# A change to a kernel

A Trainium2 kernel in raw Bass. Each change is traced through the code before it is run; then its result is given, and at the end why.

## The inputs

From the reference program:

~~~python
D_MODEL = 2048
BATCH = 1
SEQ = 256
DEPTH = 2
EPS = 1e-6
POOL_WINDOWS = (2, 4, 8, 16)
POOL_GROUPS = len(POOL_WINDOWS)
POOL_WIDTH = D_MODEL // 2
POOL_GC = POOL_WIDTH // POOL_GROUPS
DSA_HEADS = 16
DSA_HEAD_DIM = 64
DSA_WIDTH = DSA_HEADS * DSA_HEAD_DIM
IDX_HEADS = 16
IDX_DIM = 64
DSA_MAX_TOPK = 256
Q_BLOCK = 128
SWA_Q_HEADS = 32
SWA_KV_HEADS = 4
SWA_HEAD_DIM = 64
SWA_WIDTH = SWA_Q_HEADS * SWA_HEAD_DIM
WINDOW = 128
NUM_BUCKETS = 32
MAX_DISTANCE = 1024
BIAS_HEADS = 32
EVEN_SPLITS = (POOL_WIDTH, POOL_WIDTH,
               DSA_WIDTH, DSA_HEAD_DIM, DSA_HEAD_DIM,
               DSA_WIDTH,
               IDX_HEADS * IDX_DIM, IDX_DIM, IDX_HEADS)
EVEN_IN = sum(EVEN_SPLITS)
EVEN_OUT_IN = POOL_WIDTH + DSA_WIDTH
ODD_SPLITS = (SWA_WIDTH, SWA_KV_HEADS * SWA_HEAD_DIM, SWA_KV_HEADS * SWA_HEAD_DIM, SWA_WIDTH)
ODD_IN = sum(ODD_SPLITS)
DEPTH_2 = 1
N_HEADS = 8
HEAD_DIM = 128
ATTN_W = N_HEADS * HEAD_DIM
MOBA_BLOCK = 256
MOBA_TOPK = 3
LRU_CONV = 4
def setup_inputs(seed=0):
    out = dict(first_inputs(seed))
    for name, value in second_inputs(seed + 1).items():
        if name != "x":
            out[name + "_2"] = value
    return out
def setup_inputs(seed=0):
    import zlib
    import numpy as np
    out = dict(_drawn_inputs(seed))
    spreads = {}
    factors = {'even_norm': 2.721,
     'even_pool_scale': 5.976,
     'even_q_gain': 8.0,
     'even_k_gain': 8.0,
     'odd_norm': 8.0,
     'odd_q_gain': 8.0,
     'odd_k_gain': 8.0,
     'odd_sinks': 8.775,
     'norm_mix_g_2': 12.13,
     'gate_b_2': 30.915,
     'rel_table_2': 200.0,
     'lru_ba_2': 200.0,
     'lru_bx_2': 200.0,
     'norm_mlp_g_2': 110.139,
     'final_g_2': 21.78,
     'lru_conv_b_2': 64.0,
     'lru_lambda_2': 26.472,
     'w_attn_o_2': 7.786,
     'lru_conv_w_2': 8.0,
     'lru_wa_2': 8.0,
     'lru_wx_2': 8.0,
     'w_lru_o_2': 8.0}
    for name, (base, spread) in spreads.items():
        noise = np.random.default_rng([zlib.crc32(name.encode()), seed]).standard_normal(out[name].shape)
        drawn = base * np.exp(spread * noise) if base else spread * noise
        out[name] = jnp.asarray(drawn.astype(out[name].dtype))
    for name, factor in factors.items():
        out[name] = (out[name] * factor).astype(out[name].dtype)
    return out
~~~

## The kernel

This version passes the check below. Parts that the changes do not touch are left out, as marked.

~~~python
import math
from contextlib import ExitStack, contextmanager
import numpy as np
import concourse.bass as bass
from concourse import mybir
F32 = mybir.dt.float32
F32R = mybir.dt.float32r
ALU = mybir.AluOpType
ACT = mybir.ActivationFunctionType
AX_X = mybir.AxisListType.X
P = 128
T = 256
D = 2048
NT = D // P
HALF = NT // 2
# ... lines 16 to 18 left out
SUB = 1024
AHEAD = 4
RING = 8
# ... lines 22 to 49 left out
WIDE = 512
ROUNDS = D // WIDE
LAST_SUBS = 4
WARM = 18
SMALL = {}
# ... lines 55 to 61 left out
class Count:
    def __init__(self, sem):
        self.sem, self.base, self.i, self.step = sem, 0, None, 0
    @property
    def value(self):
        return self.base if self.i is None else self.i * self.step + self.base
    def add(self, n=1):
        self.base += n
        return self.value
@contextmanager
def loop(eng, n, steps):
    starts = [c.base for c, _ in steps]
# ... lines 74 to 77 left out
    for (c, step), start in zip(steps, starts):
        assert c.base == start + step, (c.sem, c.base - start, step)
        c.base, c.i = start + n * step, None
class Attention:
# ... lines 82 to 96 left out
    def n_flushes(self, u):
        return sum(last for *_, last in self.units[:u])
# ... lines 99 to 104 left out
    def place(self, u, kt):
        chunk, qt, _ = self.units[u]
# ... lines 107 to 113 left out
    def high_at(self, u):
        last = u == len(self.units) - 1
        return self.gate_at(u) + (0 if last or (self.heads, u) in ((SWA_HEADS, 5), (SWA_HEADS, 9)) else 1)
# ... lines 117 to 124 left out
BEFORE = {}
# ... lines 126 to 131 left out
def build(nc, x_in, w_in, small_in_dram, tables_in, onehot_in, const_in, final_in, gate_in, out):
    n_subs = w_in.shape[0]
# ... lines 134 to 140 left out
    def view(name, shape, offset, dt=F32):
        return nc.alloc_sbuf_tensor_at(name, shape, dt, offset=offset)
    with ExitStack() as ctx:
        def sem(name):
            return ctx.enter_context(nc.semaphore(name))
        X = fixed("X", [P, NT, T])
        ring_at = place[0]
        RAW = fixed("RAW", [P, RING, SUB])
        WL = view("WL", [P, RING, SUB], ring_at, F32R)
        WH = fixed("WH", [P, AHEAD, SUB], F32R)
# ... lines 151 to 154 left out
        G2 = fixed("G2", [P, NT, 2, T], F32R)
        GH, GL = G2[:, :, 0, :], G2[:, :, 1, :]
        s_at = place[0]
        S = fixed("S", [P, 8 * HALF, T])
        small = fixed("small", [P, N_SMALL])
        ident = fixed("ident", [P, P])
        ones = fixed("ones", [P, P])
# ... lines 162 to 177 left out
        q_var = fixed("q_var", [P, 2, 16])
        gg = fixed("gg", [P, 2])
        def unit(k):
            return s_at + 4 * UNIT * k
# ... lines 182 to 210 left out
        XC2 = view("XC2", [P, HALF, 2, T], gunit(2), F32R)
        XCH, XCL = XC2[:, :, 0, :], XC2[:, :, 1, :]
# ... lines 213 to 215 left out
        LRU_M = S[:, 24:32, :]
        XC = S[:, 56:64, :]
        SP8 = view("SP8", [P, 8, HALF], rq_at)
        MIX = view("MIX", [P, 2, D], s_at)
# ... lines 220 to 225 stand in the diff
        GAIN = view("GAIN", [P, D], s_at + 4 * 48 * T)
        Y = view("Y", [P, 2, D], s_at + 4 * 16 * T)
        SQ_OUT = view("SQ_OUT", [P, 2 * ROUNDS, WIDE], h_at)
        PART = view("PART", [P, 2, ROUNDS], s_at + 4 * 12 * T)
        LAST_RS = view("LAST_RS", [P, 2, 4], s_at + 4 * 13 * T)
# ... lines 231 to 238 left out
        def gate_sums(gate, n):
            if gate == 0:
                return LOG[:, n // 2, (n % 2) * T:(n % 2 + 1) * T]
            return OP[:, (n % 2) * T:(n % 2 + 1) * T] if n >= 2 else PT[:, 2 * n:2 * n + 2, :].rearrange("p b q -> p (b q)")
        def halves_of(block):
            return GP[:, block % 2].rearrange("p (n h) t -> p n h t", h=2)
        raw_full = [sem(f"raw_full{k}") for k in range(RING)]
        hi_ready, lo_ready, subs_used = sem("hi_ready"), sem("lo_ready"), sem("subs_used")
        highs_used = sem("highs_used")
        psum_free, lo_taken = sem("psum_free"), sem("lo_taken")
        consts_in = sem("consts_in")
        first_left = sem("first_left")
        gain_in, small_in, sq0_ready = sem("gain_in"), sem("small_in"), sem("sq0_ready")
        x_in_sem = [sem(f"x_in{k}") for k in range(4)]
        hh_ready, hl_ready = sem("hh_ready"), sem("hl_ready")
        gh_ready, gl_ready = sem("gh_ready"), sem("gl_ready")
        sq_ready, ssq_done = sem("sq_ready"), sem("ssq_done")
        var_ready, std_ready = sem("var_ready"), sem("std_ready")
        gate_ready = sem("gate_ready")
        dve_step, pool_step, act_step = sem("dve_step"), sem("pool_step"), sem("act_step")
        consts_set = sem("consts_set")
        rows_done, rows_copied, rows_stored = sem("rows_done"), sem("rows_copied"), sem("rows_stored")
        bias_in = [sem("bias_in0"), sem("bias_in1")]
        idx_ready, idx_free, relu_used = sem("idx_ready"), sem("idx_free"), sem("relu_used")
        score_ready, score_causal = sem("score_ready"), sem("score_causal")
        log_ready, log_free = sem("log_ready"), sem("log_free")
        max_ready, p_ready = sem("max_ready"), sem("p_ready")
# ... lines 266 to 271 stand in the diff
        gate_b_in = [sem(f"gate_b_in{k}") for k in range(3)]
        q2_squared, q2_summed, q2_taken = sem("q2_squared"), sem("q2_summed"), sem("q2_taken")
        silu1, silu2, kv_head_ready = sem("silu1"), sem("silu2"), sem("kv_head_ready")
        once = {n: sem(n) for n in (
# ... lines 276 to 283 left out
        def _(sp):
            for k in range(AHEAD):
                sp.dma_start(X[:, 4 * k:4 * k + 4, :], x_in[:, 4 * k:4 * k + 4, :]).then_inc(x_in_sem[k], 16)
                sp.dma_start(RAW[:, k, :], w_in[k]).then_inc(raw_full[k], 16)
            for k in range(AHEAD, RING):
                sp.dma_start(RAW[:, k, :], w_in[k]).then_inc(raw_full[k], 16)
            with sp.Fori(1, n_subs // RING) as i:
                for k in range(RING):
                    sp.wait_ge(subs_used, RING * i + (k + 1 - RING))
                    sp.dma_start(RAW[:, k, :], w_in[RING * i + k]).then_inc(raw_full[k], 16)
# ... lines 294 to 301 left out
        def _(pe):
            sub, blk = Count(subs_used), Count(psum_free)
            pt_free = [None]
            def three(o, wh, wl, r2, start, stop):
                pe.matmul(o, wh, r2[:, 0, :], start=start, stop=False, skip_group_check=True)
                high = pe.matmul(o, wh, r2[:, 1, :], start=False, stop=False, skip_group_check=True)
                return high, pe.matmul(o, wl, r2[:, 0, :], start=False, stop=stop, skip_group_check=True)
            def by_halves(o, w, r, start, stop):
                for m in range(2):
# ... lines 311 to 319 stand in the diff
                elif blk.base >= 2:
                    pe.wait_ge(psum_free, blk.value - 1)
                blk.add()
                return blk.base - 1
            def gemm(R2, nkt=NT, k0=0, ready=None, tiles=None, tick=None, after={}, order=range(NT)):
                ps = halves_of(open_block())
                for group in [(j,) for j in range(nkt // 4)] if ready or tiles is not None else [range(nkt // 4)]:
                    for i, j in enumerate(group):
                        if ready is not None:
                            done, before, step = ready
                            pe.wait_ge(done, before + step * (j + 1))
                        pe.wait_ge(hi_ready, sub.value + i + 1)
                        wh = WH[:, (sub.base + i) % AHEAD].rearrange("p (k n) -> p k n", k=4)
                        for k in range(4):
                            if tiles is not None:
                                pe.wait_ge(hl_ready, tiles + 4 * j + k + 1)
                            for n in range(2):
                                mm = pe.matmul(ps[:, n], wh[:, k, n * P:(n + 1) * P], R2[:, k0 + order[4 * j + k]],
                                               start=(j == 0 and k == 0), stop=False, skip_group_check=True)
                        mm.then_inc(highs_used, 1)
# ... lines 340 to 346 stand in the diff
                                               R2[:, k0 + order[4 * j + k], 0, :], start=False,
                                               stop=(4 * j + k == nkt - 1), skip_group_check=True)
                        mm.then_inc(subs_used, 1)
                        sub.add()
                        if j in after:
# ... lines 352 to 358 stand in the diff
                                     start=start, stop=stop, skip_group_check=True)
                def highs(slot, j, h, k):
# ... lines 361 to 368 stand in the diff
                for j in range(n - LAST_SUBS if last else n):
                    if first is not None:
                        pe.wait_ge(gl_ready, first + j)
                    pe.wait_ge(hi_ready, sub.value + 1)
                    for k in range(2):
                        if tiles is not None:
                            pe.wait_ge(hl_ready, tiles + 2 * j + k + 1)
# ... lines 376 to 382 stand in the diff
                    sub.add()
                    if j in after:
                        after[j]()
# ... lines 386 to 393 stand in the diff
                            if h:
                                mm.then_inc(subs_used, 1)
                        if h == 0:
                            mm.then_inc(half_done, 1)
            def gemm_two(R2, tiles, waits, tick):
                places, n = [], 0
                for b, group in ((0, (0, 1)), (1, (0, 1)), (0, (2,)), (1, (2,)), (0, (3,)), (1, (3,))):
# ... lines 401 to 403 left out
                    for i, j in enumerate(group):
                        if b == 0:
                            pe.wait_ge(gl_ready, waits[j])
                        pe.wait_ge(hi_ready, sub.value + i + 1)
                        wh = WH[:, (sub.base + i) % AHEAD].rearrange("p (k n) -> p k n", k=4)
                        for k in range(4):
                            for m in range(2):
                                mm = pe.matmul(ps[:, m], wh[:, k, m * P:(m + 1) * P], R2[:, tiles[4 * j + k]],
                                               start=(j == 0 and k == 0), stop=False, skip_group_check=True)
                        mm.then_inc(highs_used, 1)
# ... lines 414 to 420 stand in the diff
                                               R2[:, tiles[4 * j + k], 0, :], start=False,
                                               stop=(j == 3 and k == 3), skip_group_check=True)
                        mm.then_inc(subs_used, 1)
                        sub.add()
            def gemm_pair(R2, tiles, waits, tick):
                halves, n = [], 0
                for b, pairs in ((0, range(6)), (1, range(6)), (0, (6, 7)), (1, (6, 7))):
                    if pairs[0] == 0:
                        halves.append(GP[:, open_block() % 2])
                    for j in pairs:
                        if b == 0 and j % 2 == 0:
# ... lines 432 to 438 stand in the diff
                                c = slice(m * P, (m + 1) * P)
                                high, mm = three(halves[b][:, m], wh[:, k, c], wl[:, k, c], R2[:, kt],
                                                 start=(j == 0 and k == 0 and m % 2 == 0), stop=(j == 7 and k == 1))
                        high.then_inc(highs_used, 1)
                        mm.then_inc(subs_used, 1)
                        sub.add()
                        tick(n)
                        n += 1
            def gemms(n, R2):
                with loop(pe, n, [(sub, 4 * AHEAD), (blk, 4)]):
                    for _ in range(4):
                        gemm(R2)
            def ssq(n):
                pe.wait_ge(sq_ready, n + 1)
                for k in range(1 if n else 2):
                    mm = pe.matmul(OP[:, 0:T], ones[:, :], SQACC[:, k, :], start=(k == 0), stop=(n > 0 or k == 1))
# ... lines 455 to 463 left out
            def attend(a, tick, q_of, k_of, v_of):
                u0, bank0, pk0, f0, _ = BEFORE[a]
                L = LBUF[a]
                for u, d, flush in reversed(a.due(tick)):
                    chunk, qt, _ = a.units[u]
# ... lines 469 to 480 left out
                for u, d, flush in reversed(a.due(tick)):
                    chunk, qt, _ = a.units[u]
# ... lines 483 to 506 left out
                for u, d, _ in reversed(a.due(tick)):
# ... lines 508 to 519 left out
            for _ in range(WARM):
                pe.matmul(OP[:, 0:P], ones[:, :], ones[:, :], start=True, stop=True)
            gemm(H2, tiles=0)
# ... lines 523 to 539 left out
            def tick1(n):
# ... lines 541 to 547 left out
                if n == 7:
                    pe.wait_ge(once["ksq1"], 1)
                    pe.wait_ge(rows_copied, 1)
                    pe.matmul(LOG[:, 0, 0:T], ones[0:HD, :], KSQ1[0:HD, :], start=True, stop=True)\
# ... lines 552 to 568 left out
                       lambda h, kt: V1[:, kt, HD:2 * HD])
            for b in range(20):
                gemm(H2, tick=lambda j: tick1(4 * b + j))
            for half in range(2):
                ps = GP[:, open_block() % 2]
# ... lines 574 to 580 stand in the diff
                            c = slice(n * P, (n + 1) * P)
                            kt = 4 * half + 2 * g + k
                            high, mm = three(ps[:, 2 * g + n], wh[:, g, k, c], wl[:, g, k, c], G2[:, kt],
                                       start=(k == 0 and n == 0), stop=(k == 1))
                high.then_inc(highs_used, 1)
                mm.then_inc(subs_used, 1)
                sub.add()
                tick1(L1_POOL + half)
            gemm_two(G2, L1_OUT_TILES, (2, 4, 5, 6), lambda n: tick1(L1_POOL + 2 + n))
            for _ in range(2):
                gemm(G2, order=L1_OUT_TILES)
            gemms(1, G2)
            gemm(H2, tiles=16)
            ssq(1)
            gemm(H2)
            def tick2(n):
# ... lines 597 to 599 left out
                if n == 4:
                    pe.wait_ge(once["ksq2"], 1)
                    pe.wait_ge(log_free, BEFORE[SWA][1])
                    for a in range(2):
                        r = slice(HD * a, HD * a + HD)
                        mm = pe.matmul(LOG[r, 0, :].rearrange("p (a t) -> p a t", a=2), ones[r, 0:HD],
# ... lines 606 to 625 left out
            gemm_pair(G2, range(NT), (8, 10, 12, 14), lambda n: tick2(64 + n))
            gemms(1, G2)
            by_token(H2, tiles=32, after={3: lambda: ssq(2)})
            by_token(H2)
# ... lines 630 to 635 left out
            def lru_gates(half):
                if half == 0:
                    pe.wait_ge(once["xc_lo"], 1)
                    pe.wait_ge(log_free, BEFORE[MOBA][1] + MOBA.n_banks(4))
                    pe.wait_ge(*pt_free[0])
                else:
                    pe.wait_ge(once["lru_taken"], 1)
                slot, low = take_sub()
# ... lines 644 to 650 stand in the diff
                sub.add()
            for b in range(20):
                gemm(H2, tick=lambda j: tick3(4 * b + j))
                if 4 * b + 4 in (L3_GATES, L3_GATES + 8):
                    lru_gates((4 * b + 4 - L3_GATES) // 8)
            for B2, k0, ready in ((G2, 0, (gl_ready, 18)), (G2, HALF, (gl_ready, 19))):
                with loop(pe, 2, [(sub, 3 * RING), (blk, 4)]):
                    for _ in range(2):
                        by_token(H2)
                        pe.wait_ge(*ready)
                        by_token(B2, 4, k0)
# ... lines 662 to 664 left out
            for q in range(ROUNDS):
                by_token(H2, after={3 + 2 * h: lambda h=h: turn_mix(q - 1, h) for h in range(2)} if q else {})
                pe.wait_ge(once["sc_lo1"], 1)
                by_token(SC2, 4)
            gemm(G2, ready=(gl_ready, 19, 2), after={h: lambda h=h: turn_mix(3, h) for h in range(2)})
            for b in range(3):
                gemm(G2)
            gemms(1, G2)
            gemm(H2, tiles=48)
# ... lines 674 to 677 left out
            turn(0)
            for n in range(1, 8):
                gemm(H2)
                turn(n)
# ... lines 682 to 698 stand in the diff
                    if sub.i is not None or sub.base >= AHEAD:
# ... lines 700 to 705 stand in the diff
            def block_splits(tick=None, subs=4):
                if tick:
                    for j in range(2):
                        tick(j)
# ... lines 710 to 715 left out
            def leave_low(subs):
                act.wait_ge(subs_used, used.add(subs))
                if blk.base:
                    act.wait_ge(psum_free, blk.value)
                blk.add()
                act.activation(LO[:, :, :], halves_of(blk.base - 1)[:, :, 1, :], ACT.Copy).then_inc(lo_taken, 1)
# ... lines 722 to 730 left out
            def h_hi(gain, t0, n, ready):
                act.wait_ge(*ready)
                for k in range(n):
                    act.activation(HH[:, bass.ds(t0 + k, 1), :], X[:, bass.ds(t0 + k, 1), :], ACT.Copy,
                                   scale=small[:, bass.ds(t0 + (SMALL[gain] + k), 1)]).then_inc(hh_ready, 1)
            def two_residual_blocks(gain, tick):
                splits(8, tick)
                for t0, subs, more in ((0, 7, 1), (2, 1, 3)):
                    used.add(subs)
                    blk.add()
                    h_hi(gain, t0, 2, (psum_free, blk.value))
# ... lines 742 to 744 left out
                h_hi(gain, 4, 2, (psum_free, blk.value))
                for t0 in range(6, NT, 2):
                    wide_splits(4)
                    h_hi(gain, t0, 2, (psum_free, blk.value))
            def paired_residual_blocks(gain, tick):
                wide_splits(14, tick)
                first = (psum_free, blk.value)
                splits(1)
                h_hi(gain, 0, 4, first)
# ... lines 754 to 756 left out
                second = (psum_free, blk.value)
# ... lines 758 to 762 left out
                h_hi(gain, 8, 2, (psum_free, blk.value))
                for t0 in (10, 12, 14):
                    wide_splits(4)
                    h_hi(gain, t0, 2, (psum_free, blk.value))
            def mix_hi(q, h):
                act.wait_ge(mix_turned, 2 * q + h + 1)
                act.activation(GH[:, 4 * q:4 * q + 4, h * P:(h + 1) * P], PT[:, :, :], ACT.Copy).then_inc(gh_ready, 1)
            def residual_blocks(gain):
                for b in range(8):
                    wide_splits(4, lambda j: mix_hi(3, j) if b == 0 and j < 2 else None)
                    h_hi(gain, 2 * b, 2, (psum_free, blk.value))
            def attend(a, tick):
                u0, _, pk0, f0, v0 = BEFORE[a]
# ... lines 776 to 778 left out
                for u, d, flush, chunk, qt, fl in due:
                    if d == 3:
# ... lines 781 to 783 left out
                        if a is SWA:
# ... lines 785 to 790 left out
                for u, d, flush, chunk, qt, fl in due:
                    if d == 5:
                        nk, c = P * (qt + 1), 4 * (chunk % a.per)
                        act.wait_ge(sums_ready, u0 + u + 1)
                        for h in range(4):
                            ins = act.activation(L[:, u % 2, h, 0:nk], L[:, u % 2, h, 0:nk], ACT.Copy,
                                                 scale=r_sums[:, c + h:c + h + 1])
                        ins.then_inc(p_scaled, 1)
                for u, d, flush, chunk, qt, fl in due:
                    turned = d - a.turn_at(u)
                    if turned in range(len(a.packs(u))):
# ... lines 802 to 809 left out
                        act.activation(pts[:, place, :].rearrange("p (b q) -> p b q", b=4), PT[:, :, :],
                                       ACT.Copy).then_inc(pt_taken, 1)
                    if flush == 1:
# ... lines 813 to 815 left out
                        act.activation(TF[:, :], OP[:, :], ACT.Copy).then_inc(ot_taken, 1)
                for u, d, flush, chunk, qt, fl in due:
                    if flush == a.high_at(u):
                        t0 = 4 * (a.n_flushes(u) // 2) + (HALF if a is DSA else 0)
                        act.wait_ge(ot_taken if a is MOBA else gated, fl + 1)
                        act.activation(GH[:, t0:t0 + 4, qt * P:(qt + 1) * P],
                                       TF[:, :].rearrange("p (b q) -> p b q", b=4), ACT.Copy).then_inc(gh_ready, 1)
            act.dma_start(small[:, 0:NT], small_in_dram[:, 0:NT]).then_inc(gain_in, 16)
            act.wait_ge(consts_set, 1)
            act.activation(gg[:, 0:1], ones[:, 0:1], ACT.Copy).then_inc(act_step, 1)
# ... lines 826 to 841 left out
            def tick1(n):
# ... lines 843 to 859 left out
                if n in L1_SILU:
                    half = L1_SILU.index(n)
                    act.wait_ge(psum_free, 15 + 2 * half)
                    g = S[:, 16 + 4 * half:20 + 4 * half, :]
                    act.activation(g, g, ACT.Silu).then_inc(silu1, 1)
                if n == L1_POOL - 5:
                    act.wait_ge(once["pooled"], 1)
                    act.activation(GH[:, 0:8, :], S[:, 0:8, :], ACT.Copy).then_inc(once["pooled_hi"], 1)
                if n in (L1_POOL - 2, L1_POOL):
                    half = n // L1_POOL
                    act.wait_ge(psum_free, L1_PROJ - 2 + 2 * half)
                    g = S[:, 32 + 4 * half:36 + 4 * half, :]
# ... lines 872 to 874 left out
            for half in range(2):
                wide_splits(1, lambda j: tick1(L1_POOL + half))
                act.wait_ge(psum_free, blk.value)
                act.activation(GH[:, 4 * half:4 * half + 4, :], S[:, 24 + 4 * half:28 + 4 * half, :], ACT.Copy)\
# ... lines 879 to 883 left out
            def tick2(n):
# ... lines 885 to 901 left out
                if n in L2_ROOT:
                    root(q_var[:, 0, :], q_var[:, 1, :])
# ... lines 904 to 911 left out
            with loop(act, 2, rounds):
                for _ in range(4):
                    block_splits()
            def lru_sigmoids(gate, half):
                dst, b = ((LRU_M, "ba"), (LRU_I, "bx"))[gate]
                for n in range(4):
                    t = 4 * half + n
                    ins = act.activation(dst[:, t, :], gate_sums(gate, n), ACT.Sigmoid, bias=col(b, t))
                return ins
            def sc_hi(half):
                act.wait_ge(once[f"sc_ready{half}"], 1)
                t = slice(4 * half, 4 * half + 4)
                act.activation(SCH[:, t, :], S[:, 16 + 4 * half:20 + 4 * half, :], ACT.Copy)\
                   .then_inc(once[f"sc_hi{half}"], 1)
            def tick3(n):
                attend(MOBA, n)
                if n == L3_CONV + 16:
                    act.wait_ge(once["xc_ready"], 1)
                    act.activation(XCH[:, :, :], XC, ACT.Copy).then_inc(once["xc_hi"], 1)
                if n == L3_CONV + 17:
                    act.wait_ge(once["abs_lam"], 1)
                    act.activation(SP8[:, 1, :], SP8[:, 0, :], ACT.Exp, scale=-1.0).then_inc(once["exp_lam"], 1)
                if n == L3_GATES:
                    act.wait_ge(subs_used, lru_subs[0])
# ... lines 936 to 938 left out
                if n == L3_GATES + 8:
                    act.wait_ge(subs_used, lru_subs[1])
# ... lines 941 to 945 left out
                if n in (L3_LRU - 1, L3_LRU):
                    for t in range(4 * (n - L3_LRU + 1), 4 * (n - L3_LRU + 2)):
                        ins = act.activation(LRU_A[:, t, :], LRU_M[:, t, :], ACT.Exp, scale=SP8[:, 6, t:t + 1])
# ... lines 949 to 951 left out
                if n == L3_LRU + 1:
                    for t in range(HALF):
                        act.activation(LRU_M[:, t, :], LRU_M[:, t, :], ACT.Tanh, scale=SP8[:, 7, t:t + 1])
                if n == L3_LRU + 2:
                    act.activation(LRU_A2[:, :, :], LRU_A[:, :, :], ACT.Square).then_inc(once["a_squared"], 1)
                if n == L3_LRU + 4:
                    act.wait_ge(once["m2_ready"], 1)
                    act.activation(LRU_M, LRU_M, ACT.Sqrt, scale=2.0 ** 100).then_inc(once["mult_ready"], 1)
# ... lines 960 to 963 left out
                if n == L3_LRU + 17:
                    act.wait_ge(once["lru_ready"], 1)
                    act.activation(GH[:, 8:16, :], S[:, 32:40, :], ACT.Copy).then_inc(gh_ready, 1)
# ... lines 967 to 969 left out
            for b in range(20):
                block_splits(lambda j: tick3(4 * b + j))
                if 4 * b + 4 in (L3_GATES, L3_GATES + 8):
                    splits(1)
                    used.add(1)
                    lru_subs.append(sub.base - AHEAD)
            sc_hi(1)
            def gates():
                act.wait_ge(psum_free, blk.value)
                act.activation(SG[:, :, :], SG[:, :, :], ACT.Sigmoid).then_inc(gate_ready, 1)
            for branch in range(2):
                with loop(act, 2, [(sub, 24), (blk, 4), (used, 24)] + [(c, 16 * 3) for c in raw]):
                    for _ in range(2):
# ... lines 983 to 985 left out
            for q in range(ROUNDS):
# ... lines 987 to 990 left out
            def hidden_hi(t0):
                act.wait_ge(psum_free, blk.value)
                act.activation(GH[:, bass.ds(t0, 2), :], UT, ACT.Square)
                act.activation(UU, UT, ACT.Square).then_inc(gh_ready, 1)
            def take_turned(n):
                q, h = n // 2, n % 2
                act.wait_ge(xt_ready, n + 1)
                act.activation(XT[:, h, WIDE * q:WIDE * q + WIDE].rearrange("p (b t) -> p b t", b=4), PT[:, :, :],
                               ACT.Copy).then_inc(xt_taken, 1)
# ... lines 1000 to 1002 left out
            for g in range(4):
# ... lines 1004 to 1015 left out
                            block_splits()
                            hidden_hi(8 * i + 2 * b)
                if g < 3:
                    with loop(act, 2, [(sub, 16), (blk, 2), (used, 16)] + [(c, 16 * 2) for c in raw]):
# ... lines 1020 to 1026 stand in the diff
                    last_square(q, h)
                    if q == ROUNDS - 1:
                        root(LAST_RS[:, h, 0:1], LAST_RS[:, h, 1:2])
                        act.wait_ge(last_rs, h + 1)
                        c = slice(2 * WIDE, 3 * WIDE)
                        act.activation(Y[:, h, c], Y[:, h, c], ACT.Copy, scale=LAST_RS[:, h, 2:3])\
                           .then_inc(third_ready, 1)
        @block.vector
        def _(dve):
            sub, used, blk = Count(lo_ready), Count(subs_used), Count(psum_free)
            hh, gh, gr, steps_n = Count(hh_ready), Count(gh_ready), Count(gate_ready), Count(dve_step)
# ... lines 1038 to 1047 stand in the diff
                    if tick:
                        tick(j)
            def block_splits(tick):
                tick(0)
                tick(1)
# ... lines 1053 to 1059 left out
            def block_done(n):
                dve.wait_ge(subs_used, used.add(n))
                blk.add()
                return GP[:, (blk.base - 1) % 2]
            def whole(dst, n=4):
# ... lines 1065 to 1067 left out
                return dve.tensor_tensor(dst, halves_of(blk.base - 1)[:, :, 0, :], LO[:, :, :], ALU.add)
# ... lines 1069 to 1105 left out
            def add_residual(t0, subs=4):
                block_done(subs)
                ps, s = halves_of(blk.base - 1), bass.ds(t0, 2)
                step(dve.tensor_tensor(X[:, s, :], ps[:, :, 0, :], X[:, s, :], ALU.add))
                dve.tensor_tensor(X[:, s, :], ps[:, :, 1, :], X[:, s, :], ALU.add).then_inc(psum_free, 1)
            def add_tokens(q, half=None):
                ps = block_done(8).rearrange("p (h n) t -> p h (n t)", h=2)
                for h in range(2):
                    x = XT[:, h, bass.ds(WIDE * q, WIDE)]
                    ins = dve.tensor_tensor(x, ps[:, h], x, ALU.add)
                    if half is not None and h == 0:
                        ins.then_inc(half, 1)
# ... lines 1118 to 1163 left out
            def attend(a, tick, scale, gate=None, mask=None):
                u0, bank0, pk0, f0, _ = BEFORE[a]
# ... lines 1166 to 1169 left out
                for u, d, flush, chunk, qt, fl in due:
                    if flush == a.high_at(u) + 1:
                        t0 = 4 * (a.n_flushes(u) // 2) + (HALF if a is DSA else 0)
                        q = slice(qt * P, (qt + 1) * P)
                        g_lo(GL[:, t0:t0 + 4, q], tf, GH[:, t0:t0 + 4, q])
                for u, d, flush, chunk, qt, fl in due:
                    if d == 4:
                        c = slice(4 * (chunk % a.per), 4 * (chunk % a.per) + 4)
                        dve.wait_ge(p_ready, u0 + u + 1)
                        if a is SWA:
# ... lines 1180 to 1182 left out
                for u, d, flush, chunk, qt, fl in due:
                    if gate is not None and flush == a.gate_at(u):
                        g = a.n_flushes(u) // 2
                        dve.wait_ge(gate, g + 1)
# ... lines 1187 to 1189 left out
                for u, d, flush, chunk, qt, fl in due:
                    if d == 1:
# ... lines 1192 to 1197 left out
                        for heads in a.banks(u):
                            dve.wait_ge(log_ready, bank + 1)
                            for m, h in enumerate(heads):
                                ins = dve.scalar_tensor_tensor(
                                    out=L[:, u % 2, h, 0:nk], in0=LOG[:, bank % 2, m * nk:(m + 1) * nk],
                                    scalar=scale(4 * chunk + h, qt), in1=B[:, gc % 2, h, nk - 1::-1],
# ... lines 1204 to 1207 left out
                        if mask is not None:
# ... lines 1209 to 1212 left out
                        if a is SWA:
# ... lines 1214 to 1231 left out
            dve.tensor_tensor(gg[:, 0:1], col("dsa_q"), col("dsa_k"), ALU.mult)
            step(dve.tensor_tensor(gg[:, 1:2], col("swa_q"), col("swa_k"), ALU.mult))
# ... lines 1234 to 1253 left out
            def tick1(n):
# ... lines 1255 to 1264 left out
                if n == 8:
                    rsqrt(LOG[:, 0, 0:T], HD, TF[:, 0:T], TF[:, T:], RK1[:, :], (once["ksq1_summed"], 1))
                    for a in range(2):
                        ins = dve.scalar_tensor_tensor(out=KT1[HD * a:HD * a + HD, :], in0=EA[0:HD, :],
                                                       scalar=gg[0:HD, 0:1], in1=RK1[0:HD, :], op0=ALU.mult,
# ... lines 1270 to 1290 left out
                attend(DSA, n, lambda h, qt: rq[:, 16 * qt + h:16 * qt + h + 1], gate=silu1,
# ... lines 1292 to 1300 left out
            for half in range(2):
                ps = block_done(1)
                dve.wait_ge(once["silu_pool"], half + 1)
                for k in range(4):
                    t = 4 * half + k
# ... lines 1306 to 1308 left out
                splits(1, lambda j: tick1(L1_POOL + half))
                t = slice(4 * half, 4 * half + 4)
                g_lo(GL[:, t, :], S[:, 24 + 4 * half:28 + 4 * half, :], GH[:, t, :])
# ... lines 1312 to 1317 left out
            def tick2(n):
# ... lines 1319 to 1326 left out
                if n in L2_HEADS:
                    k = L2_HEADS.index(n)
                    r = slice(HD * (k % 2), HD * (k % 2) + HD)
                    for a in range(2):
                        step(dve.scalar_tensor_tensor(out=K2[HD * a:HD * a + HD, k, :], in0=KV2[r, k // 2, :],
                                                      scalar=gg[r, 1:2], in1=RK2[r, k // 2, :], op0=ALU.mult,
                                                      op1=ALU.mult))
                    dve.sem_inc(kv_head_ready, 1)
                if n in L2_VAR:
                    j = L2_VAR.index(n)
                    variance(PT[:, 0, 0:16], HD, q_var[:, 0, :], (q2_summed, j + 1))
                    dve.wait_ge(var_ready, std.base + 1)
                    dve.sem_inc(q2_taken, 1)
                attend(SWA, n, lambda h, qt: rq[:, 16 * (h // 8) + 8 * qt + h % 8:16 * (h // 8) + 8 * qt + h % 8 + 1],
                       gate=silu2)
                if n - 2 in L2_SUMS:
                    j = L2_SUMS.index(n - 2)
                    y = rq[:, 16 * j:16 * j + 16]
                    rsqrt_of(q_var[:, 0, :], q_var[:, 1, :], y)
# ... lines 1346 to 1371 left out
            def taps(dst, src, t, name, n, bias=None):
                w = col(name, HALF * (n - 1) + t)
                if bias is None:
# ... lines 1375 to 1386 left out
            def sc_product(half):
                sb, conv = S[:, 16 + 4 * half:20 + 4 * half, :], S[:, 48 + 4 * half:52 + 4 * half, :]
                dve.wait_ge(psum_free, L3_BLOCKS - 2 + 2 * half)
                dve.tensor_tensor(sb, sb, conv, ALU.mult)\
                   .then_inc(once[f"sc_ready{half}"], 1)
            def sc_lo(half):
                dve.wait_ge(once[f"sc_hi{half}"], 1)
                t = slice(4 * half, 4 * half + 4)
                dve.tensor_tensor(SCL[:, t, :], S[:, 16 + 4 * half:20 + 4 * half, :], SCH[:, t, :].bitcast(F32),
                                  ALU.subtract).then_inc(once[f"sc_lo{half}"], 1)
# ... lines 1397 to 1465 left out
            def mix_block(branch, q, tick=None):
# ... lines 1467 to 1476 left out
                for h in range(2):
# ... lines 1478 to 1481 left out
                    if branch:
                        if h:
                            dve.wait_ge(psum_free, blk.value)
# ... lines 1485 to 1489 left out
            for branch in range(2):
                dve.wait_ge(gate_b_in[branch], 16)
                with loop(dve, 2, [(sub, 24), (used, 24), (blk, 4), (gr, 2)] + [(steps_n, 2)] * branch) as i:
# ... lines 1493 to 1495 left out
            for q in range(ROUNDS):
# ... lines 1497 to 1503 left out
            for g in range(4):
# ... lines 1505 to 1516 left out
                if g == 0:
                    dve.wait_ge(xt_taken, 2 * ROUNDS)
                if g < 3:
                    with loop(dve, 2, [(sub, 16), (used, 16), (blk, 2)]) as i:
# ... lines 1521 to 1527 left out
            def last_norm(h):
                c = slice(3 * WIDE, 4 * WIDE)
                dve.wait_ge(*((psum_free, blk.value + 1) if h else (half_added, ROUNDS)))
                step(dve.tensor_tensor(Y[:, h, c], XT[:, h, c], GAIN[:, c], ALU.mult))
                dve.wait_ge(last_squares, 2 * ROUNDS - 1 + h)
                n = LAST_RS[:, h]
                step(dve.tensor_reduce(n[:, 3:4], PART[:, h, :], AX_X, ALU.add))
                dve.tensor_scalar(n[:, 0:1], n[:, 3:4], 1.0 / D, EPS, ALU.mult, ALU.add).then_inc(var_ready, 1)
                rsqrt_of(n[:, 0:1], n[:, 1:2], n[:, 2:3])
                dve.sem_inc(last_rs, 1)
                dve.tensor_scalar(Y[:, h, 0:2 * WIDE], Y[:, h, 0:2 * WIDE], n[:, 2:3], None, ALU.mult)\
                   .then_inc(out_ready, 1)
# ... lines 1540 to 1550 stand in the diff
                dve.wait_ge(*((subs_used, used.value + 8) if h else (half_done, 1)))
                x = XT[:, h, 3 * WIDE:]
                dve.tensor_tensor(x, GP[:, blk.base % 2, 2 * h:2 * h + 2, :].rearrange("p n t -> p (n t)"), x, ALU.add)\
                   .then_inc(psum_free if h else half_added, 1)
                last_norm(h)
        @block.gpsimd
        def _(pool):
# ... lines 1558 to 1585 left out
            step(pool.memset(ones[:, :], 1.0))
# ... lines 1587 to 1598 left out
            pool.affine_select(out=s, in_=s, compare_op=ALU.is_ge, fill=FUTURE, base=0,
# ... lines 1600 to 1620 left out
            squares(2, lambda j: (psum_free, L2_BLOCKS - (5, 4, 2, 0)[j]))
            load_biases(MOBA, (0, 1))
            for k, done in enumerate(((once["lru_ready"], 1), (once["lru_ready"], 1), (gl_ready, 19))):
                pool.wait_ge(*done)
                pool.dma_start(GATE_B[k][:, :], gate_in[k:k + 1, :].to_broadcast([P, D])).then_inc(gate_b_in[k], 16)
# ... lines 1626 to 1631 stand in the diff
                  / np.float32(math.log(max_distance / 16)) * np.float32(16)).astype(np.int32)
    return np.where(n < 16, n, np.minimum(large, 31))
def shape_constants():
    onehot = np.zeros((33, 3, ROWS), np.float32)
# ... lines 1636 to 1648 left out
def blocks(w, cols, wide=256, tiles=range(NT)):
    w = w[:, cols]
    k, n = w.shape
    w = w.reshape(k // P, P, n)[list(tiles)[:k // P]]
    per = SUB // wide
    w = w.reshape(k // (per * P), per, P, n // wide, wide).transpose(3, 0, 2, 1, 4)
    return w.reshape(-1, P, SUB)
# ... lines 1656 to 1660 left out
def weight_stream(a):
# ... lines 1662 to 1665 left out
    subs = [keys.reshape(4, 4, P, 256).transpose(0, 2, 1, 3).reshape(4, P, SUB)]
    subs += [blocks(w, r(at, 1024)) for at in (4224, 2048, 0, 3200, 1024)]
    pw = f["even_pool_w"].reshape(2, 2, 2, P, 256)
    subs += [pw.transpose(0, 3, 1, 2, 4).reshape(2, P, SUB),
# ... lines 1670 to 1681 left out
    for k, n in enumerate(("w_attn_o_2", "w_lru_o_2", "w_sc_o_2")):
        gates = blocks(w, r(8192 + D * k, D), WIDE).reshape(4, 8, P, SUB)
        outs = blocks(f[n], r(0, D), WIDE).reshape(4, 4, P, SUB)
        subs += [np.concatenate([gates, outs], axis=1).reshape(-1, P, SUB)]
    subs += [blocks(f["w_out_2"], r(0, D))]
    up = blocks(f["w_mlp_up_2"], r(0, 4 * D)).reshape(4, 32, P, SUB)
# ... lines 1688 to 1690 left out
def tiles(v):
    return np.asarray(v, np.float32).reshape(-1, P).T
def kernel(**a):
# ... lines 1694 to 1697 left out
    small = np.concatenate(
        [tiles(a[n][0]) for n in ("even_norm", "odd_norm", "norm_mix_g_2", "norm_mlp_g_2")]
        + [tiles(a["even_pool_scale"][0])]
        + [twice(a[n][0]) for n in ("even_q_gain", "even_k_gain", "odd_q_gain", "odd_k_gain")]
        + [tiles(v) for v in a["lru_conv_w_2"][0]]
        + [tiles(a[n][0]) for n in ("lru_conv_b_2", "lru_ba_2", "lru_bx_2", "lru_lambda_2")]
        + [tiles(v) for v in a["sc_conv_w_2"][0]]
# ... lines 1705 to 1721 left out
~~~

## The check

Each version is built for the chip and then run in the instruction-level simulator with its race detector on. The run must end, and the outputs must be finite and agree with the reference within bounds. A version can fail by a data race, a semaphore race, a deadlock, NaN or inf, wrong values, a read of memory that it has not written, or a refusal by the build. The simulator fills memory that was never written with NaN and refuses most reads of bytes that still belong to an earlier tile.

## Change 1, to the kernel above

~~~diff
--- before.py
+++ after.py
@@ -220,6 +220,7 @@
         SG = view("SG", [P, 2, WIDE], s_at + 4 * 16 * T)
         YT = view("YT", [P, 2, WIDE], s_at + 4 * 20 * T)
         GATE_B = [view(f"GATE_B{k}", [P, D], s_at + 4 * t * T) for k, t in enumerate((24, 56, 32))]
+        NEG_HIGH = view("NEG_HIGH", [P, 2, SUB], s_at + 4 * 56 * T, F32R)
         UT = S[:, 0:2, :]
         UU = S[:, 4:6, :]
         XT = view("XT", [P, 2, D], s_at + 4 * 32 * T)
@@ -266,6 +267,7 @@
         pt_ready, pt_taken, pv_done = sem("pt_ready"), sem("pt_taken"), sem("pv_done")
         sums_ready, p_scaled, ot_taken, gated = sem("sums_ready"), sem("p_scaled"), sem("ot_taken"), sem("gated")
         out_ready, out_done, last_squares = sem("out_ready"), sem("out_done"), sem("last_squares")
+        neg_ready, low_summed = sem("neg_ready"), [sem("low_summed0"), sem("low_summed1")]
         xt_ready, xt_taken, gain_last, last_rs = sem("xt_ready"), sem("xt_taken"), sem("gain_last"), sem("last_rs")
         half_done, half_added, third_ready = sem("half_done"), sem("half_added"), sem("third_ready")
         mix_ready, mix_turned = sem("mix_ready"), sem("mix_turned")
@@ -311,9 +313,13 @@
                     c = slice(HD * m, HD * m + HD)
                     mm = pe.matmul(o[c], w[:, c], r, start=start, stop=stop, skip_group_check=True)
                 return mm
-            def take_sub():
+            def take_sub(j=0, summed=None):
                 pe.wait_ge(lo_ready, sub.value + 1)
-                return sub.base % AHEAD, sub.base % RING
+                if summed is not None and sub.base >= n_subs - 27 and sub.base % 2:
+                    n = (sub.base - (n_subs - 27)) // 2
+                    pe.wait_ge(low_summed[n % 2], 16 * (n // 2 + 1))
+                    return sub.base % AHEAD, NEG_HIGH[:, n % 2]
+                return sub.base % AHEAD, WL[:, sub.base % RING]
             def open_block():
                 if blk.base == 2 and blk.i is None:
                     pe.wait_ge(first_left, 1)
@@ -340,7 +346,7 @@
                         if tick and j % 2:
                             tick(j // 2)
                     for j in group:
-                        wl = WL[:, take_sub()[1]].rearrange("p (k n) -> p k n", k=4)
+                        wl = take_sub()[1].rearrange("p (k n) -> p k n", k=4)
                         for k in range(4):
                             for n in range(2):
                                 mm = pe.matmul(ps[:, n, 1, :], wl[:, k, n * P:(n + 1) * P],
@@ -352,7 +358,7 @@
                             after[j]()
                         if tick and j % 2:
                             tick(2 + j // 2)
-            def by_token(R2=G2, n=8, k0=0, first=None, tiles=None, after={}, last=False):
+            def by_token(R2=G2, n=8, k0=0, first=None, tiles=None, after={}, last=False, summed=None):
                 ps = GP[:, open_block() % 2].rearrange("p (h n) t -> p h (n t)", h=2)
                 def held(part, h, w, j, k, start=False, stop=False):
                     return pe.matmul(ps[:, h], R2[:, k0 + 2 * j + k, part, h * P:(h + 1) * P], w[:, k],
@@ -361,8 +367,8 @@
                     w = WH[:, slot].rearrange("p (k n) -> p k n", k=2)
                     held(0, h, w, j, k, start=(j == 0 and k == 0))
                     return held(1, h, w, j, k)
-                def lows(slot, j, h):
-                    w = WL[:, slot].rearrange("p (k n) -> p k n", k=2)
+                def lows(low, j, h):
+                    w = low.rearrange("p (k n) -> p k n", k=2)
                     for k in range(2):
                         mm = held(0, h, w, j, k, stop=(j == n - 1 and k == 1))
                     return mm
@@ -376,7 +382,7 @@
                         for h in range(2):
                             mm = highs(sub.base % AHEAD, j, h, k)
                     mm.then_inc(highs_used, 1)
-                    _, low = take_sub()
+                    _, low = take_sub(j, summed)
                     for h in range(2):
                         mm = lows(low, j, h)
                     mm.then_inc(subs_used, 1)
@@ -386,8 +392,12 @@
                 if last:
                     for h in range(2):
                         for i in range(LAST_SUBS):
-                            j, slot, low = n - LAST_SUBS + i, (sub.base + i) % AHEAD, (sub.base + i) % RING
+                            j, slot, low = n - LAST_SUBS + i, (sub.base + i) % AHEAD, WL[:, (sub.base + i) % RING]
                             pe.wait_ge(lo_ready, sub.value + i + 1)
+                            if i % 2:
+                                m = (sub.base + i - (n_subs - 27)) // 2
+                                pe.wait_ge(low_summed[m % 2], 16 * (m // 2 + 1))
+                                low = NEG_HIGH[:, m % 2]
                             for k in range(2):
                                 highs(slot, j, h, k)
                             mm = lows(low, j, h)
@@ -414,7 +424,7 @@
                         tick(n)
                         n += 1
                     for j in group:
-                        wl = WL[:, take_sub()[1]].rearrange("p (k n) -> p k n", k=4)
+                        wl = take_sub()[1].rearrange("p (k n) -> p k n", k=4)
                         for k in range(4):
                             for m in range(2):
                                 mm = pe.matmul(ps[:, m, 1, :], wl[:, k, m * P:(m + 1) * P],
@@ -432,7 +442,7 @@
                             pe.wait_ge(gl_ready, waits[j // 2])
                         slot, low = take_sub()
                         wh = WH[:, slot].rearrange("p (k n) -> p k n", k=2)
-                        wl = WL[:, low].rearrange("p (k n) -> p k n", k=2)
+                        wl = low.rearrange("p (k n) -> p k n", k=2)
                         for k in range(2):
                             kt = tiles[2 * j + k]
                             for m in range(4):
@@ -574,7 +584,7 @@
                 pe.wait_ge(once["pooled_lo"], 1)
                 slot, low = take_sub()
                 wh = WH[:, slot].rearrange("p (g k n) -> p g k n", g=2, k=2)
-                wl = WL[:, low].rearrange("p (g k n) -> p g k n", g=2, k=2)
+                wl = low.rearrange("p (g k n) -> p g k n", g=2, k=2)
                 for g in range(2):
                     for k in range(2):
                         for n in range(2):
@@ -644,7 +654,7 @@
                 for gate in range(2):
                     for n in range(4):
                         c = slice((4 * gate + n) * P, (4 * gate + n + 1) * P)
-                        high, mm = three(gate_sums(gate, n), WH[:, slot, c], WL[:, low, c], XC2[:, 4 * half + n],
+                        high, mm = three(gate_sums(gate, n), WH[:, slot, c], low[:, c], XC2[:, 4 * half + n],
                                    start=(n % 2 == 0), stop=True)
                 high.then_inc(highs_used, 1)
                 mm.then_inc(subs_used, 1)
@@ -682,17 +692,16 @@
             for g in range(4):
                 if g:
                     gemms(2, H2)
-                by_token(first=28 + 8 * g)
-                by_token()
-                by_token()
-                by_token(last=(g == 3))
+                by_token(first=28 + 8 * g, summed=(0 if g == 3 else None))
+                for q in range(1, 4):
+                    by_token(last=(g == 3 and q == 3), summed=(8 * q if g == 3 else None))
         @block.scalar
         def _(act):
             sub, blk = Count(hi_ready), Count(psum_free)
             raw = [Count(raw_full[k]) for k in range(RING)]
             var, used = Count(var_ready), Count(subs_used)
             rounds = [(sub, 16), (blk, 4), (used, 16)] + [(c, 16 * 2) for c in raw]
-            def splits(n, tick=None):
+            def splits(n, tick=None, summed=None):
                 for j in range(n):
                     slot, full = sub.base % AHEAD, sub.base % RING
                     act.wait_ge(raw_full[full], raw[full].add(16))
@@ -700,6 +709,12 @@
                         act.wait_ge(highs_used, sub.value - (AHEAD - 1))
                         act.wait_ge(lo_ready, sub.value - (AHEAD - 1))
                     act.activation(WH[:, slot], RAW[:, full], ACT.Copy).then_inc(hi_ready, 1)
+                    if summed is not None and sub.base % 2:
+                        m = (sub.base - (n_subs - 27)) // 2
+                        if m >= 2:
+                            act.wait_ge(subs_used, sub.value - 3)
+                        act.activation(NEG_HIGH[:, m % 2], RAW[:, full], ACT.Copy, scale=-1.0)\
+                           .then_inc(neg_ready, 1)
                     sub.add()
                     if tick:
                         tick(j)
@@ -1020,7 +1035,7 @@
                         for _ in range(2):
                             wide_splits(8)
             for q in range(ROUNDS):
-                splits(min(8, n_subs - sub.base))
+                splits(min(8, n_subs - sub.base), summed=8 * q)
                 blk.add()
                 for h in range(2):
                     act.wait_ge(*((psum_free, blk.value) if h else (half_added, q + 1)))
@@ -1038,10 +1053,14 @@
             std, lo = Count(std_ready), Count(lo_taken)
             adds = [(sub, 16), (used, 16), (blk, 4), (steps_n, 4)]
             rounds = adds + [(lo, 4)]
-            def splits(n, tick=None):
+            def splits(n, tick=None, summed=None):
                 for j in range(n):
                     low = sub.base % RING
                     dve.wait_ge(hi_ready, sub.value + 1)
+                    if summed is not None and sub.base % 2:
+                        dve.tensor_copy(q_var[:, 0, (n_subs - 1 - sub.base) // 2:(n_subs - 1 - sub.base) // 2 + 1], ones[:, 0:1]).then_inc(lo_ready, 1)
+                        sub.add()
+                        continue
                     dve.tensor_tensor(WL[:, low], RAW[:, low], WH[:, sub.base % AHEAD].bitcast(F32), ALU.subtract)\
                        .then_inc(lo_ready, 1)
                     sub.add()
@@ -1540,11 +1559,11 @@
                 c = slice(3 * WIDE, 4 * WIDE)
                 dve.tensor_scalar(Y[:, h, c], Y[:, h, c], n[:, 2:3], None, ALU.mult).then_inc(out_ready, 1)
             for q in range(ROUNDS - 1):
-                splits(min(8, n_subs - sub.base))
+                splits(min(8, n_subs - sub.base), summed=8 * q)
                 add_tokens(q, half_added)
                 if q:
                     last_gain(q - 1)
-            splits(n_subs - sub.base)
+            splits(n_subs - sub.base, summed=8 * (ROUNDS - 1))
             dve.wait_ge(psum_free, blk.value)
             step(last_gain(ROUNDS - 2))
             for h in range(2):
@@ -1626,6 +1645,10 @@
             squares(3, lambda j: (psum_free, MIX_BLOCKS + 2 + 2 * j))
             pool.wait_ge(psum_free, OUT_BLOCKS)
             pool.dma_start(GAIN[:, :], final_in.to_broadcast([P, D])).then_inc(gain_last, 16)
+            for m in range(14):
+                pool.wait_ge(neg_ready, m + 1)
+                pool.dma_start(NEG_HIGH[:, m % 2, :], w_in[n_subs - 27 + 2 * m], accum_op=ALU.add)\
+                    .then_inc(low_summed[m % 2], 16)
 def buckets(max_distance):
     n = np.arange(T)
     large = 16 + (np.log(np.maximum(n, 1).astype(np.float32) / np.float32(16))
~~~

### Trace

1. Hunks in order.
- `NEG_HIGH`: a [P, 2, 1024] F32R view at tiles 56 to 63 of `S`.
- Semaphores `neg_ready`, `low_summed0` and `low_summed1`.
- `take_sub` returns an AP for the low part: `WL[:, slot]`, or `NEG_HIGH[:, n % 2]` for late odd subs.
- `gemm`, `gemm_two`, `gemm_pair`, the pool product and `lru_gates` use that AP.
- `by_token` gains `summed`; its `last` branch picks `NEG_HIGH` for odd `i`.
- The four final `by_token` calls of g == 3 pass `summed`.
- Scalar `splits` writes `NEG_HIGH` and increments `neg_ready`.
- Vector `splits` replaces the odd subtraction by a one-column copy into `q_var` that increments `lo_ready`.
- gpsimd issues 14 accumulating DMAs from `w_in`.

2. Do the AP substitutions leave old behaviour alone? With `summed=None`, `take_sub` returns `WL[:, sub.base % RING]`. `gemm` and `gemm_two` rearrange element [1]; `gemm_pair` and the pool product rearrange `low`; `lru_gates` slices `low[:, c]`; `lows` rearranges its argument. Each printed caller has the same bytes as before.

3. Which subs go the new way on each engine? Write N for `n_subs`; the RING-sized load loop makes N a multiple of 8, so N is even. PE's four last blocks cover N-32 to N-1; its test accepts odd subs from N-27, giving n = 0 to 13. Scalar and Vector have no such lower test. Could Scalar start at N-31 with m = -2? Both split engines run AHEAD = 4 in front: `lru_subs.append(sub.base - AHEAD)` gives the lead, and `min(8, n_subs - sub.base)` fits 8, 8, 8, 4. The first summed splits cover N-28 to N-21, with odd subs N-27, N-25, N-23, N-21, so m = 0, 1, 2, 3. The last cover N-4 to N-1, m = 12 and 13. Fourteen writes match `range(14)`. The lines bringing `sub.base` to N-28 are partly left out, but the printed 8-sub calls and remainder agree with it.

4. Does the DMA fetch the same sub? For m = 0 it reads `w_in[N-27]`, for m = 6 `w_in[N-15]`, for m = 13 `w_in[N-1]`. These equal Scalar's subs. The slots are 0, 0 and 1 for these m, and PE computes the same `n % 2`. In the last branch i = 1 gives N-3, m = 12, slot 0, threshold 16 * 7 = 112; i = 3 gives N-1, m = 13, slot 1, threshold 112. Seven DMAs increment each semaphore, so 112 is exactly reached.

5. Is the value right? Scalar writes the F32R rounding of -RAW, the negative of `WH`. The DMA adds the original weight: w - high, the value Vector's `ALU.subtract` gave. RAW still holds the original at Scalar's second read, because `WL` aliases RAW but Vector no longer writes it for odd subs. Even subs keep the old path.

6. Is the DMA legal? It is issued by `pool.dma_start`, source F32 in DRAM, destination F32R in SBUF, 128 by 1024 with each element named once. The Trainium skill's DMA page puts both per-element accumulation and a cast on SWDGE, and says a float32r destination always casts. It does not say whether the two may be combined in one DMA; that remains the build uncertainty. `scale=-1.0` is an ordinary immediate on Scalar.

7. Can a `NEG_HIGH` slot be overwritten while in use? For m = 2, sub s = N-23, Scalar waits `subs_used >= N-26`, so sub N-27 has been consumed, which is m = 0. For m = 7, s = N-13 and the wait N-16 covers N-17, m = 5. For m = 13, s = N-1 and the wait N-4 covers N-5, m = 11; that sub belongs to PE's ordinary loop, before the repeated last four. PE's use itself followed `low_summed`, so the former accumulation had landed. The slot reuse closes on `act.wait_ge(subs_used, sub.value - 3)`.

8. Could an intermediate DMA count satisfy a wait? `low_summed[0]` for m = 0 reaches 16. DMA m = 2 needs `neg_ready` 3, which needs PE past m = 0. Two DMAs in flight together are m and m+1, on separate semaphores, so DMA increments for different slots never mix. The accumulate reads its destination after `pool.wait_ge(neg_ready, m + 1)`, an increment carried by the activation itself.

9. Does RAW get reloaded during the second Scalar read? SP reloads on `subs_used`. PE increments it for an odd sub only after `low_summed`, hence after the DMA, `neg_ready` and the Scalar read. That order holds although `lo_ready` now comes earlier. `WH` is still protected by `highs_used`; Vector no longer reads `WH` for odd subs.

10. What occupied tiles 56 to 63? Printed views are `XC` and `GATE_B1`; the latter serves mix branch 1, long before the final projection, and later Scalar `psum_free` waits follow Vector's blocks. At the end UT is 0 to 1, UU 4 to 5, Y 16 to 31, XT 32 to 47, GAIN 48 to 55. `NEG_HIGH` takes 2 * 1024 * 4 = 8192 bytes, exactly eight tiles and the end of `S`. Left-out views there cannot be checked.

11. Is the Vector token safe? Index (N-1-sub)/2 goes 13 at N-27, 7 at N-15, 0 at N-1, all within 16 columns. `q_var` printed uses end with the layer 2 statistics, whose handoffs have finished. `ones` was set by gpsimd; Vector follows `hi_ready`, from Scalar after `consts_set`. Both operands are F32 SBUF. Each sub still gives one `lo_ready`.

12. Can the stronger Scalar wait form a cycle? At q = 0, s = N-21 needs N-25 used, the end of PE block 0, whose inputs are already split. At q = 1, s = N-13 needs N-17, the end of block 1. At q = 3, s = N-1 needs N-5; Scalar split it in q = 2, and Vector's `add_tokens(1)` frees the bank pair for block 3. Vector's odd token needs only `hi_ready`. gpsimd reaches its loop after `psum_free` OUT_BLOCKS and the gain DMA, both earlier than this projection. No cycle appears.

13. The riskiest new access is the accumulation into a reused `NEG_HIGH` slot; its consumer wait closes it from one side and `neg_ready` from the other. Left-out offsets and acceptance of an accumulating F32R cast remain as doubts, without a printed failure. The forecast is a pass.

Verdict before the run: it passes the check (chance of passing: 76 in 100).

### Result

The version passed the check. It also gave the right result on a Trainium2 chip.

## Why change 1 passed

A near version failed with a data race:

~~~text
RaceCondition: Single-core race (core 0)
WRITE(gg_74) without proper synchronization with prior op WRITE(gg_74) which is DVE instruction #1724, but this WRITE is only synchronized with DVE instructions through #1721.
Prior Instruction I-21055 : DVE TensorCopy wait:S[hi_ready]>=758 out=[dt.float32@gg_74_set:[[2, 128], [1, 1]]] in=[dt.float32@ones_58_set:[[128, 128], [1, 1]]]  update:S[lo_ready]++1
Current Instruction I-21059 : DVE TensorCopy wait:S[hi_ready]>=760 out=[dt.float32@gg_74_set:[[2, 128], [1, 1]]] in=[dt.float32@ones_58_set:[[128, 128], [1, 1]]]  update:S[lo_ready]++1
~~~

From that version to this one (the hunks that bear on the fault; 4 others are left out):

~~~diff
--- before.py
+++ after.py
@@ -1058,6 +1058,6 @@
                     low = sub.base % RING
                     dve.wait_ge(hi_ready, sub.value + 1)
-                    if summed is not None and j % 2:
-                        dve.tensor_copy(gg[:, 0:1], ones[:, 0:1]).then_inc(lo_ready, 1)
+                    if summed is not None and sub.base % 2:
+                        dve.tensor_copy(q_var[:, 0, (n_subs - 1 - sub.base) // 2:(n_subs - 1 - sub.base) // 2 + 1], ones[:, 0:1]).then_inc(lo_ready, 1)
                         sub.add()
                         continue
~~~

Each skipped odd sub still needs a Vector instruction to carry `lo_ready`, and consecutive ones have no completion wait between them. The easiest place to break is therefore the dummy output. The near version wrote `gg[:, 0:1]` every time. Its message names two such Vector copies, I-21055 at `hi_ready`>=758 and I-21059 at >=760, both writing column 0 of `gg`. The second is synchronized with Vector instructions only through #1721, while the first is #1724. Waiting on Scalar's `hi_ready` at >=760 does not show that this earlier Vector write landed.

The passing copy writes `q_var[:, 0, (n_subs - 1 - sub.base) // 2]`, columns 13 down to 0, each once, so no two dummy writes overlap. That same-queue Vector writes to one address need an ordering is the message's rule. The Trainium skill supports only the neighbouring case: the Vector drain does not make a same-engine read-after-write safe.

The remaining data path holds because PE waits for `low_summed[n % 2]`, and Scalar waits `subs_used >= sub.value - 3` before reusing a slot. The `n_subs - 27` base also matches the four-sub lead. Four other hunks between the near version and this one are not printed, so whether the near version had a further fault cannot be read here.

The trace in hindsight. The forecast was right. The slot and semaphore tracing in steps 3, 4, 7 and 8 closes the real data hazards: 14 odd subs, thresholds ending at 112, reuse waits reaching N-27, N-17 and N-5. The near version's hazard was only grazed: step 11 computed columns 13, 7 and 0 but used them for "all within 16 columns", without asking whether two dummy writes could share an address. Step 6's doubt about an accumulating DMA from F32 into F32R is settled by the build, and the right chip result shows it worked there. Steps 3, 10 and 11 leaned partly on left-out lines: the sub position at N-28, other views on tiles 56 to 63, and the earlier `q_var` uses.

To carry over. When a dummy Vector instruction is added only to carry a semaphore, check that successive ones write different bytes or are ordered by a completion wait. When a producer runs ahead of a consumer, check that both compute the slot from the same absolute index.
